# A change to a kernel

A Trainium2 kernel in Tile. Each change is traced through the code before it is run; then its result is given, and at the end why.

## The inputs

From the reference program:

~~~python
D_MODEL = 1024
BATCH = 1
SEQ = 512
DEPTH = 2
N_MEM = 256
NORM_EPS = 1e-6
NEG_INF = -1e30
ATTN_BLOCK = 128
LRU_WIDTH = 1024
LRU_BLOCKS = 16
LRU_BLOCK_DIM = LRU_WIDTH // LRU_BLOCKS
CONV_WIDTH = 4
LRU_C = 8.0
LRU_A_MIN = 0.9
LRU_A_MAX = 0.999
DIL_GROUPS = ((128, 1), (512, 4), (2048, 16))
DIL_HEADS = 4
DIL_HEAD_DIM = 128
DIL_WIDTH = DIL_HEADS * DIL_HEAD_DIM
DIL_QKV = len(DIL_GROUPS) * DIL_WIDTH
MEM_HEADS = 4
MEM_HEAD_DIM = 64
MEM_WIDTH = MEM_HEADS * MEM_HEAD_DIM
NSA_HEADS = 16
NSA_KV_GROUPS = 2
NSA_HEADS_PER_GROUP = NSA_HEADS // NSA_KV_GROUPS
NSA_HEAD_DIM = 64
NSA_WIDTH = NSA_HEADS * NSA_HEAD_DIM
NSA_KV = NSA_KV_GROUPS * NSA_HEAD_DIM
CMP_BLOCK = 32
CMP_STRIDE = 16
SLC_BLOCK = 64
SLC_TOP_N = 8
WIN_SIZE = 512
PHI_HIDDEN = 256
SEL_FORCE = 1e6
N_EVEN = (DEPTH + 1) // 2
N_ODD = DEPTH // 2
HAWK_IN_SPLITS = (LRU_WIDTH, LRU_WIDTH, DIL_QKV, DIL_QKV, DIL_QKV, DIL_WIDTH, MEM_WIDTH, MEM_WIDTH)
HAWK_IN = sum(HAWK_IN_SPLITS)
MEM_LEN = 256
def setup_inputs(seed=0):
    out = dict(first_inputs(seed))
    for name, value in second_inputs(seed + 1).items():
        if name != "x":
            out[name + "_2"] = value
    return out
def setup_inputs(seed=0):
    import zlib
    import numpy as np
    out = dict(_drawn_inputs(seed))
    spreads = {}
    factors = {'hawk_norm': 5.693,
     'hawk_gate_a_b': 8.0,
     'hawk_gate_x_b': 8.0,
     'hawk_mem_norm': 8.0,
     'nsa_norm': 7.273,
     'nsa_pe_k': 8.0,
     'nsa_pe_v': 2.949,
     'nsa_mem_norm': 8.0,
     'mem_2': 3.609,
     'lambda_q1_2': 4.649,
     'lambda_k1_2': 4.924,
     'lambda_q2_2': 8.0,
     'lambda_k2_2': 6.804,
     'diff_subln_g_2': 38.924,
     'w_mem_kv_2': 3.529,
     'w_br_mem_2': 3.528,
     'router_bias_2': 6.895}
    for name, (base, spread) in spreads.items():
        noise = np.random.default_rng([zlib.crc32(name.encode()), seed]).standard_normal(out[name].shape)
        drawn = base * np.exp(spread * noise) if base else spread * noise
        out[name] = __import__('jax').numpy.asarray(drawn.astype(out[name].dtype))
    for name, factor in factors.items():
        out[name] = (out[name] * factor).astype(out[name].dtype)
    return out
~~~

## The kernel

This version passes the check below. Parts that the changes do not touch are left out, as marked.

~~~python
import math
from contextlib import ExitStack, contextmanager
import concourse.bass as bass
import concourse.tile as tile
from concourse import mybir
from concourse.masks import make_identity
F32 = mybir.dt.float32
F32R = mybir.dt.float32r
BF16 = mybir.dt.bfloat16
I32 = mybir.dt.int32
AF = mybir.ActivationFunctionType
OP = mybir.AluOpType
AX = mybir.AxisListType
PSUM = bass.MemoryType.PSUM
DRAM = bass.MemoryType.DRAM
P = 128
T = 512
D = 1024
# ... lines 19 to 28 left out
ALPHA = 4.0 ** 0.25
N_OV = 7
RAW = 6, 2
ORDER = (0, 2, 1, 2, 0, 2, 2, 1, 2, 0, 2, 1)
SLOTS = (16 + N_OV) * P
T2 = (26, 30, 45, 26)
def slopes(n):
    return [float(2.0 ** (-8.0 * (i + 1) / n)) for i in range(n)]
class K:
    def __init__(self, tc, I, es):
        self.tc, self.nc, self.I = tc, tc.nc, I
        pool = lambda name, bufs=1, **kw: es.enter_context(tc.tile_pool(name=name, bufs=bufs, **kw))
# ... lines 41 to 47 stand in the diff
        old = getattr(self, "ph", None), getattr(self, "pp", None), getattr(self, "bufs", None)
        self.bufs = {"t2": t2, "e": e, "r": r, "pj": pj, "ps": ps, "pt": pt, "po": po}
        with self.tc.tile_pool(name=name, bufs=1) as self.ph:
            with self.tc.tile_pool(name=name + "p", bufs=1, space=PSUM) as self.pp:
                yield
        self.ph, self.pp, self.bufs = old
    def t2(self, dt=F32, name="t"):
        return self.ph.tile([P, 512], dt, name=name, tag="t2", bufs=self.bufs["t2"])
    def rt(self, name="r", dt=F32):
# ... lines 57 to 62 left out
    def x2(self):
        return [self.t2(F32, "x") for _ in range(2)]
    def small(self, shape, dt=F32, name="s", bufs=3):
        return self.ph.tile([P] + list(shape), dt, name=name, tag=name, bufs=bufs)
    def pj(self, name="pj"):
        return self.pp.tile([P, 512], F32, name=name, tag="pj", bufs=self.bufs["pj"])
    def ps(self, name="ps"):
        return self.pp.tile([P, 512], F32, name=name, tag="ps", bufs=self.bufs["ps"])
    def pt(self, name="pt"):
        return self.pp.tile([P, 512], F32, name=name, tag="pt", bufs=self.bufs["pt"])
    def po(self, name="po"):
        return self.pp.tile([P, 512], F32, name=name, tag="po", bufs=self.bufs["po"])
    def hi(self, out, src, scale=1.0, bias=None):
        if bias is not None or not isinstance(scale, float):
            self.nc.scalar.activation(out, src, AF.Identity, bias=0.0 if bias is None else bias, scale=scale)
        elif scale == 1.0:
            self.nc.scalar.copy(out, src)
        else:
            self.nc.scalar.activation(out, src, AF.Copy, scale=scale)
    def lo(self, out, src, h, scale=1.0):
        if isinstance(scale, float) and scale == 1.0:
            self.nc.vector.tensor_tensor(out, src, h.bitcast(F32), op=OP.subtract)
        else:
            self.nc.vector.scalar_tensor_tensor(out, src, scale, h.bitcast(F32), op0=OP.mult, op1=OP.subtract)
    def split(self, src, scale=1.0, name="y"):
        h, l = self.t2(F32R, name + "h"), self.t2(F32R, name + "l")
        n = src.shape[-1]
        self.hi(h[:, :n], src, scale)
        self.lo(l[:, :n], src, h[:, :n], scale)
        return h, l
    def chunk(self, pieces, kt=4):
        raw = self.wp.tile([P, 4, 256], F32, name="wr", tag="wr", bufs=4)
        wh = self.wp.tile([P, 4, 256], F32R, name="wh", tag="wh", bufs=3)
        wl = self.wp.tile([P, 4, 256], F32R, name="wl", tag="wl", bufs=3)
        c = 0
        for ap in pieces:
            n = ap.shape[1]
            self.nc.sync.dma_start(raw[:, :kt, c:c + n], ap.rearrange("(k p) c -> p k c", p=P))
            c += n
        self.nc.scalar.copy(wh[:, :kt, :c], raw[:, :kt, :c])
        ins = self.nc.vector.tensor_tensor(wl[:, :kt, :c], raw[:, :kt, :c], wh[:, :kt, :c].bitcast(F32), op=OP.subtract)
        if self.later:
            with self.tc.issue_after(ins.ins):
                self.later.pop()()
        return wh, wl
    def wcols(self, W, c0, n=256, k0=0, kt=8):
        out = []
        for k in range(0, kt, 4):
            m = min(4, kt - k)
            r0 = (k0 + k) * P
            ws = W if isinstance(W, list) else [(W, c0, n)]
            h, l = self.chunk([w[r0:r0 + m * P, a:a + b] for w, a, b in ws], m)
            out += [(h[:, i], l[:, i]) for i in range(m)]
        return out
    def mm3(self, ps, a, b, first, last):
        mm = self.nc.tensor.matmul
        mm(ps, a[0], b[0], start=first, stop=False)
        mm(ps, a[0], b[1], start=False, stop=False)
        mm(ps, a[1], b[0], start=False, stop=last)
    def fm(self, w, x, n=512, cols=2):
        for j in range(cols):
            ps = self.pj()
            for k in range(len(w)):
# ... lines 126 to 135 stand in the diff
        for k in range(len(w)):
            for a, tok in enumerate(toks):
                d = ps[:, a * n:(a + 1) * n]
                end = k == len(w) - 1
                mm(d, tok(x[k][0]), w[k][0][:, :n], start=k == 0 and a == 0, stop=False, skip_group_check=True)
                mm(d, tok(x[k][0]), w[k][1][:, :n], start=False, stop=False, skip_group_check=True)
                mm(d, tok(x[k][1]), w[k][0][:, :n], start=False, stop=end, skip_group_check=True)
    def rsqrt(self, y, v, n):
        nc = self.nc
        t = self.small([16], name="rs")[:, :n]
# ... lines 146 to 155 left out
    def rms(self, x, eps=1e-6):
        nc = self.nc
        s = self.small([5], name="rms")
        out = self.x2()
# ... lines 160 to 162 left out
        nc.vector.tensor_scalar(s[:, 2:3], s[:, 2:3], 1.0 / D, eps, op0=OP.mult, op1=OP.add)
# ... lines 164 to 167 left out
    def features(self, xs, i0, out, g=None, b=None):
        nc = self.nc
        c = slice(i0 * P, (i0 + 2) * P)
        for k in range(0, 8, 2):
            ps = self.pt()
            for u in range(2):
                f = (k + u) % 4 * P
                for a in range(2):
                    nc.tensor.transpose(ps[:, (2 * u + a) * P:(2 * u + a + 1) * P], xs[a][k // 4][:, f:f + P], self.ident)
            for u in range(2):
                if len(out) < 8:
                    out.append(self.xt())
# ... lines 180 to 182 left out
                if b is not None:
                    t = self.t2(F32, "xb")[:, :256]
                    nc.vector.tensor_scalar(t, src, gk, b[:, k + u:k + u + 1], op0=OP.mult, op1=OP.add)
                    self.hi(h, t)
                    self.lo(l, t, h)
                else:
                    self.hi(h, src, gk)
                    self.lo(l, src, h, gk)
    def load_x(self, src, i):
        x = self.x2()
# ... lines 193 to 195 left out
    def constants(self):
        nc, I, cp = self.nc, self.I, self.cp
        self.ident = cp.tile([P, P], F32, name="ident")
        make_identity(nc, self.ident)
# ... lines 200 to 206 left out
        for r in rows:
            src = self.ph.tile([P, P], F32, name=f"vrow{len(self.vec)}")
            n = 0
            for name, a, m in r:
                ap = I[name]
                flat = bass.AP(tensor=ap.tensor, offset=ap.offset + a * P, ap=[[P, m], [1, P]])
# ... lines 213 to 215 left out
            nc.tensor.transpose(ps[:, :n], src[:n], self.ident[:n, :n])
# ... lines 217 to 234 left out
    def mem_x(self, name, gain, halves=None, pair=None):
        nc = self.nc
        def own():
            t = self.t2(F32R, "mx")
            return t[:, :256], t[:, 256:]
        pair = pair or own
        xs = []
        for i in range(2):
            m = (halves or self.x2)()
            for h in range(2):
                nc.sync.dma_start(m[h], self.I[name][0, i * P:(i + 1) * P, h * 512:(h + 1) * 512])
            xs.append(m if gain is None else self.rms(m))
        out = []
        for k in range(8):
            ps = self.pt()
            for i in range(2):
                nc.tensor.transpose(ps[:, i * P:(i + 1) * P], xs[i][k // 4][:, k % 4 * P:(k % 4 + 1) * P], self.ident)
            h, l = pair()
            g = 1.0 if gain is None else gain[:, k:k + 1]
            self.hi(h, ps[:, :256], g)
            self.lo(l, ps[:, :256], h, g)
            out.append((h, l))
        return out
    def mem_kv(self, x, W, hd):
# ... lines 259 to 261 left out
        for c in range(0, kw, 256):
# ... lines 263 to 265 left out
            for j, ps in enumerate(self.fm(w, x, n=256)):
                if hd == 128:
                    self.hi(h[j], ps[:, :256])
                    self.lo(l[j], ps[:, :256], h[j])
# ... lines 270 to 280 left out
        for c in range(0, kw, 256):
            w = self.wcols(W, kw + c)
            ps = self.pj()
            self.tm2(w, x, [lambda v, i=i: v[:, i * P:(i + 1) * P] for i in range(2)], ps)
            for i in range(2):
                nc.scalar.copy(vs[i][:, c:c + 256], ps[:, i * 256:(i + 1) * 256])
        return khs, kls, vs
    def dup(self, ps, hs, ls):
        for a in range(2):
            src = ps[a * 64:(a + 1) * 64]
            for b in range(2):
                self.hi(hs[a][b * 64:(b + 1) * 64], src)
            for b in range(2):
                self.lo(ls[a][b * 64:(b + 1) * 64], src, hs[a][a * 64:(a + 1) * 64])
    def qstack(self, ps, scale, n=512):
        out = []
        for a in range(2):
            q = self.t2(F32R, "q2")
            src = ps[a * 64:(a + 1) * 64, :n]
            hh = q[a * 64:(a + 1) * 64, :n]
            sc = scale[a] if isinstance(scale, list) else scale
            self.hi(hh, src, sc)
            self.lo(q[(1 - a) * 64:(2 - a) * 64, :n], src, hh, sc)
            out.append(q)
        return out
    def scores(self, ps, q, kh, kl, i, n):
        mm = self.nc.tensor.matmul
        c = slice(i * P, (i + 1) * P)
# ... lines 309 to 315 left out
    def softmax_neg(self, e, ps, bias, m, l, scale=1.0):
        nc = self.nc
        nc.vector.tensor_tensor_reduce(out=e, in0=ps, in1=bias, scale=scale, scalar=3e38, op0=OP.add, op1=OP.min,
                                       accum_out=m)
        nc.scalar.activation(e, e, AF.Exp, scale=-1.0, bias=m, accum_out=l)
    def mem_attn(self, q, kv, hd, h, po, half):
# ... lines 322 to 324 left out
        s = self.small([12], name="ms")
# ... lines 326 to 339 left out
        for j in range(2):
            pt = self.pt()
            for i in range(4):
                nc.tensor.transpose(pt[:, i * P:(i + 1) * P], e[:, i * 256 + j * P:i * 256 + (j + 1) * P], self.ident)
            t = self.t2(F32, "pT")
            nc.scalar.copy(t, pt)
            pts.append(t)
        for j in range(2):
            nc.tensor.matmul(po, vs[j][:, h * hd:(h + 1) * hd], pts[j], start=j == 0, stop=j == 1)
    def silu2(self, ps, n=512):
        nc = self.nc
        t = self.t2(F32, "sz")[:, :n]
        nc.scalar.activation(t, ps, AF.Tanh, scale=0.5)
        nc.vector.scalar_tensor_tensor(t, t, 1.0, ps, op0=OP.add, op1=OP.mult)
        return t
    def out_proj(self, y, W, k0, xs):
        nc = self.nc
        for c in range(0, D, 256):
            w = self.wcols(W, c, k0=k0, kt=len(y))
            for i in range(0, 4, 2):
                ps = self.pj()
                self.tm2(w, y, [lambda v, a=a: v[:, (i + a) * P:(i + a + 1) * P] for a in range(2)], ps)
                for a in range(2):
                    x = xs[i + a][c // 512][:, c % 512:c % 512 + 256]
                    nc.vector.tensor_tensor(x, ps[:, a * 256:(a + 1) * 256], x, op=OP.add)
    def out_pairs(self, y, W, k0, xs, scale, after):
        nc = self.nc
        side = iter(())
        for i in range(0, 4, 2):
            for c in range(0, D, 256):
                w = self.wcols(W, c, k0=k0, kt=len(y))
                ps = self.pj()
                self.tm2(w, y, [lambda v, a=a: v[:, (i + a) * P:(i + a + 1) * P] for a in range(2)], ps)
                for a in range(2):
                    t = xs[i + a][c // 512][:, c % 512:c % 512 + 256]
                    nc.vector.scalar_tensor_tensor(t, t, scale, ps[:, a * 256:(a + 1) * 256], op0=OP.mult, op1=OP.add)
                next(side, None)
            side = after(i)
# ... lines 378 to 382 left out
    def hawk(self, x, after, prep):
        nc, I = self.nc, self.I
        W = I["hawk_w_in"][0]
# ... lines 386 to 412 left out
        xs = [self.load_x(I["x"][0], i) for i in range(4)]
# ... lines 414 to 476 left out
    def dilated(self, W, x, sp, sl, nscale, dx, d1, d2):
        nc = self.nc
        st = [self.small([4, 2, 2], name=f"st{g}") for g in range(3)]
# ... lines 480 to 598 left out
        for ps in self.fm(self.wcols(W, c0), x):
# ... lines 600 to 611 left out
        nc, I = self.nc, self.I
        X = []
        for name, ps in (("nsa_pe_k", psk), ("nsa_pe_v", psv)):
# ... lines 615 to 625 left out
    def compress(self, X, out):
        nc, I = self.nc, self.I
        ph = self.pj()
        w1 = {}
        for c in range(4):
            for b, name in enumerate(("nsa_phi_k_w1", "nsa_phi_v_w1")):
                raw = self.wp.tile([P, 4, 256], F32, name="wr", tag="wr", bufs=4)
# ... lines 633 to 641 left out
        pt = self.pt()
        for k in range(2):
            nc.tensor.transpose(pt[:, k * P:(k + 1) * P], h[:, k * P:(k + 1) * P], self.ident)
        hT = self.t2(F32, "hT")
# ... lines 646 to 665 left out
    def nsa(self, x, src, kv, after, prep):
        nc, I, cp = self.nc, self.I, self.ph
        W = I["nsa_w_in"][0]
# ... lines 669 to 679 left out
        for b, ps in enumerate(self.fm(w, x)):
# ... lines 681 to 691 left out
        ps = next(self.fm(self.wcols(W, 1792, 128), x, cols=1))
        gl = self.t2(F32, "gl")
        nc.vector.tensor_copy(gl[:48], ps[:48])
        pt = self.pt()
# ... lines 696 to 733 left out
        xs = [self.load_x(src, i) for i in range(4)]
# ... lines 735 to 738 left out
        for j, ps in enumerate(self.fm(self.wcols(W, c * 256), x)):
            qs += self.qstack(ps, [-0.125 / sl[c * 4 + 2 * j + a] for a in range(2)])
            yield
        for ps in self.fm(self.wcols(W, 1840 + c * 256), x):
# ... lines 743 to 746 left out
    def nsa_head(self, c, a, q, sz, pair, env, yf):
# ... lines 748 to 756 left out
        st = self.small([2, 2, 4], name="nst")
        es = [self.et("ne") for _ in range(2)]
        for i in range(4):
# ... lines 760 to 762 left out
            lo = 32 if i == 3 else 0
# ... lines 764 to 784 left out
        if b:
# ... lines 786 to 788 left out
            for u in range(2):
                nc.scalar.activation(scv[:, :, u], scv[:, :, u], AF.Exp, scale=-sl[h - 1 + u])
# ... lines 791 to 794 left out
        yield
# ... lines 796 to 798 left out
        for br in range(2):
            for grp in ((0,), (1, 3), (2,)):
                pt = self.pt()
                o = 0
                for j in grp:
                    for i in range(j, 4):
                        nc.tensor.transpose(pt[:, o:o + P], es[br][:, off[i] + j * P:off[i] + (j + 1) * P], self.ident)
                        o += P
                t = self.t2(F32, "pT")
                nc.scalar.copy(t[:, :o], pt[:, :o])
# ... lines 809 to 816 left out
        pt = self.pt()
        for i in range(4):
            nc.tensor.transpose(pt[:, i * P:(i + 1) * P], sc[:, i * P:(i + 1) * P], self.ident)
        ptc = self.t2(F32, "ptc")
        nc.scalar.copy(ptc, pt)
# ... lines 822 to 825 left out
        yf.append(t)
    def rope_tables(self):
# ... lines 828 to 834 left out
        for j, f in enumerate(INV_FREQ):
# ... lines 836 to 858 left out
        for j, name in enumerate(("lambda_q1_2", "lambda_k1_2", "lambda_q2_2", "lambda_k2_2")):
            ap = self.I[name]
            nc.sync.dma_start(lq[:, j], bass.AP(tensor=ap.tensor, offset=ap.offset, ap=[[0, P], [1, P]]))
# ... lines 862 to 873 left out
    def rope(self, ps, ip, outs):
# ... lines 875 to 877 left out
        a, b = self.t2(F32, "ro"), self.t2(F32, "rp")
# ... lines 879 to 887 left out
        else:
            for i, o in enumerate(outs):
                v = lambda t: t[:, i * 256:(i + 1) * 256].rearrange("p (h d) -> p h d", h=4)[:, :, None, :].to_broadcast([P, 4, 2, 64])
                nc.vector.tensor_tensor(o.rearrange("p (h u d) -> p h u d", h=4, u=2), v(a), v(b), op=OP.add)
    def diff_proj(self, x, W, c, out):
        nc = self.nc
        def tok(w, ip):
            ps = self.pj()
            self.tm2(w, x, [lambda u, i=i: u[:, i * P:(i + 1) * P] for i in (2 * ip, 2 * ip + 1)], ps)
            return ps
        w = self.wcols(W, 1024 + c * 256)
        kr, qr = [], []
        for ip in range(2):
            t = [self.t2(F32, "kr") for _ in range(2)]
            self.rope(tok(w, ip), ip, t)
            kr += t
            yield
        w = self.wcols(W, c * 256)
        for ip in range(2):
            t = self.t2(F32, "qr")
            self.rope(tok(w, ip), ip, [t])
            qr.append(t)
            if ip == 0:
                ks = []
                for hh in range(4):
                    pt = self.pt()
                    for i in range(4):
                        nc.tensor.transpose(pt[:, i * P:(i + 1) * P], kr[i][:, hh * P:(hh + 1) * P], self.ident)
                    ks.append(self.split(pt, 1.0, "k"))
            yield
        w = self.wcols(W, 2048 + c * 256)
        vt, qs = [], []
        for ip in range(2):
            ps = tok(w, ip)
            v = self.t2(F32, "bv")
            nc.scalar.copy(v, ps)
            vt.append(v.rearrange("p (b c) -> p b c", b=2))
            if ip == 0:
                for pair in range(2):
                    pt = self.pt()
                    for i in range(4):
                        nc.tensor.transpose(pt[:, i * P:(i + 1) * P],
                                            qr[i // 2][:, (i % 2) * 256 + pair * P:(i % 2) * 256 + (pair + 1) * P], self.ident)
                    qs += self.qstack(pt, -0.125)
            else:
                out.append((qs, ks, vt))
            yield
    def diff_head(self, l, b, qkv, gs, ya):
# ... lines 936 to 938 left out
        st = self.small([2, 2, 4], name="dst")
        es = [self.et("be") for _ in range(2)]
        for i in range(4):
            n = (i + 1) * P
            m = max(256, n)
            for u in range(2):
# ... lines 945 to 947 left out
                self.softmax_neg(es[u][:, off[i]:off[i] + n], ps[:, :n], self.cm[:, 384 - i * P:384 - i * P + n],
                                 st[:, 0, u, i:i + 1], st[:, 1, u, i:i + 1])
        nc.vector.reciprocal(st[:, 1], st[:, 1])
        nc.vector.tensor_scalar(st[:, 1, 1], st[:, 1, 1], self.nlam[:, l:l + 1], None, op0=OP.mult)
        for i in range(4):
            o = slice(off[i], off[i] + (i + 1) * P)
            nc.vector.tensor_scalar(es[1][:, o], es[1][:, o], st[:, 1, 1, i:i + 1], None, op0=OP.mult)
            nc.vector.scalar_tensor_tensor(es[0][:, o], es[0][:, o], st[:, 1, 0, i:i + 1], es[1][:, o],
                                           op0=OP.mult, op1=OP.add)
        yield
        pts = {}
        for grp in ((0,), (1, 3), (2,)):
            pt = self.pt()
            t = self.t2(F32, "pT")
            o = 0
            for j in grp:
                for i in range(j, 4):
                    nc.tensor.transpose(pt[:, o:o + P], es[0][:, off[i] + j * P:off[i] + (j + 1) * P], self.ident)
                    pts[j, i] = t[:, o:o + P]
                    o += P
            nc.scalar.copy(t[:, :o], pt[:, :o])
# ... lines 969 to 973 left out
        ss = self.small([2, 4], name="ss")
        on = self.t2(F32, "on")
# ... lines 976 to 983 left out
        yield
        pt = self.pt()
        for i in range(4):
            nc.tensor.transpose(pt[:, i * P:(i + 1) * P], on[:, i * P:(i + 1) * P], self.ident)
        t = self.t2(F32, "yt")
        self.hi(t, pt, gs)
        ya.append(t)
    def diff_attn(self, l, x, W, fill):
        gs = self.small([1], name="gs", bufs=1)
# ... lines 993 to 1005 left out
    def conv_branch(self, l, x, W):
# ... lines 1007 to 1009 left out
        for c in range(2):
            us = []
            for ps in self.fm(self.wcols(W, 4096 + c * 256), x):
                u = self.t2(F32, "cu")
                nc.scalar.copy(u, ps)
                us.append(u)
            vs = []
            for j, ps in enumerate(self.fm(self.wcols(W, 3584 + c * 256), x)):
# ... lines 1018 to 1026 left out
                vs.append(v)
            for j, ps in enumerate(self.fm(self.wcols(W, 3072 + c * 256), x)):
                nc.vector.tensor_tensor(vs[j], vs[j], ps, op=OP.mult)
                y.append(self.split(vs[j]))
        return y
    def mem_branch2(self, kv, x, W):
        y = []
        for c in range(2):
            qs = [self.split(ps, float(128 ** -0.5), "q") for ps in self.fm(self.wcols(W, 4608 + c * 256), x)]
            for a in range(2):
                po = self.po()
                self.mem_attn(qs[a], kv, 128, 2 * c + a, po, 0)
                y.append(self.split(po))
        return y
    def gated(self, y, wb, gates, m):
        nc = self.nc
        for c in range(4):
            ts = gates(c)
            for j, ps in enumerate(self.fm(self.wcols(wb, c * 256, kt=len(y)), y)):
                t = ts[j]
                nc.vector.scalar_tensor_tensor(t, t, 1.0, ps, op0=OP.add, op1=OP.mult)
                if len(m) <= 2 * c + j:
                    m.append(t)
                else:
                    nc.vector.tensor_tensor(m[2 * c + j], m[2 * c + j], t, op=OP.add)
    def gates(self, b, c, x, W, ts):
        for ps in self.fm(self.wcols(W, 5120 + b * D + c * 256), x):
            t = self.t2(F32, "gt")
            self.nc.scalar.activation(t, ps, AF.Tanh, scale=0.5)
            ts.append(t)
            yield ts
# ... lines 1058 to 1070 stand in the diff
    def normal(self, r, st, vector=0):
        for h in range(2):
            if vector:
                self.nc.vector.tensor_scalar(r[h], r[h], st[0], st[1], op0=OP.subtract, op1=OP.mult)
            else:
                self.nc.scalar.activation(r[h], r[h], AF.Identity, scale=st[1], bias=st[2])
    def affine(self, out, n, gb, mul, add):
        for h in range(2):
            mul.tensor_tensor(out[h], n[h], gb[0][h], op=OP.mult)
            add.tensor_tensor(out[h], out[h], gb[1][h], op=OP.add)
    def bcast(self, ap, l=0):
        ts = []
        for h in range(2):
            t = self.t2(F32, "bc")
            self.nc.sync.dma_start(t, bass.AP(tensor=ap.tensor, offset=ap.offset + l * D + h * 512, ap=[[0, P], [1, 512]]))
            ts.append(t)
        return ts
    def block(self, l, x, src, kv, finish):
        nc, I = self.nc, self.I
        W = I["w_in_2"][l]
        halves = lambda t: [t[:, :512], t[:, 512:]]
        vec = lambda name: self.vec[name, 0][:, l * 8:(l + 1) * 8]
        with self.phase(f"mix{l}", t2=T2[2], e=4):
# ... lines 1094 to 1100 left out
            ya = [self.split(t) for t in ya]
# ... lines 1102 to 1106 left out
            mg = [self.split(t, 0.5) for t in m]
            gb = [self.bcast(I["ln1_g_2"], l), self.bcast(I["ln1_b_2"], l)]
            xs = [self.load_x(src, i) for i in range(4)]
# ... lines 1110 to 1113 left out
            self.out_pairs(mg, I["w_out_2"][l], 0, xs, ALPHA, lambda i: self.after_mix(l, xs, i, gb, pl, x1))
            rt = self.route(pl)
            kv = self.mem_kv(mx, I["w_mem_kv_2"][1], 128) if l == 0 else None
        with self.phase(f"moe{l}", t2=T2[3], pj=5, ps=0, pt=3, po=0):
            gb = [self.bcast(I["ln2_g_2"], l), self.bcast(I["ln2_b_2"], l)]
            f = self.moe(l, x1, rt)
# ... lines 1120 to 1122 left out
    def after_mix(self, l, xs, i0, gb, pl, x1):
        nc = self.nc
        vec = lambda name: self.vec[name, 0][:, l * 8:(l + 1) * 8]
        st = [self.ln_stats(xs[i0 + a]) for a in range(2)]
        yield
        for a in range(2):
            self.normal(xs[i0 + a], st[a], a)
        yield
        self.logits(xs[i0:i0 + 2], vec("ln1_g_2"), vec("ln1_b_2"), pl, i0)
        yield
        for a in range(2):
            t = self.x2()
            self.affine(t, xs[i0 + a], gb, nc.gpsimd, nc.gpsimd)
            h, lo = [self.wp.tile([P, D], F32R, name="x1", tag="xt", bufs=8) for _ in range(2)]
            for u in range(2):
                o = slice(u * 512, (u + 1) * 512)
                self.hi(h[:, o], t[u])
                self.lo(lo[:, o], t[u], h[:, o])
            x1[i0 + a] = h, lo
    def moe_constants(self):
# ... lines 1143 to 1149 left out
        self.ov = cp.tile([P, N_OV], F32, name="ov")
        nc.gpsimd.iota(self.ov, pattern=[[1, N_OV]], base=0, channel_multiplier=0, allow_small_or_imprecise_dtypes=True)
# ... lines 1152 to 1157 left out
        nc.gpsimd.memset(self.one16, 1.0)
        self.rb = cp.tile([P, 16], F32, name="rb")
        ap = self.I["router_bias_2"]
        nc.sync.dma_start(self.rb, bass.AP(tensor=ap.tensor, offset=ap.offset, ap=[[0, P], [1, 16]]))
        self.wrt = cp.tile([P, 8, 16], F32, name="wrt")
        nc.sync.dma_start(self.wrt, self.I["w_router_2"].rearrange("(k p) e -> p k e", p=P))
        self.yd = self.dp.tile([SLOTS, D], F32, name="yd")
    def clear_slots(self):
# ... lines 1166 to 1172 stand in the diff
        nc = self.nc
        bc = lambda u: u[:, :, None].to_broadcast([P, 4, 16])
        nc.vector.tensor_reduce(mx, v, axis=AX.X, op=OP.max)
        nc.vector.tensor_tensor(t, v, bc(mx), op=OP.is_equal)
        nc.vector.tensor_tensor(t, t, self.rev[:, None, :].to_broadcast([P, 4, 16]), op=OP.mult)
        m2 = self.small([4], name="fm2")
        nc.vector.tensor_reduce(m2, t, axis=AX.X, op=OP.max)
        nc.vector.tensor_tensor(oh, t, bc(m2), op=OP.is_equal)
    def logits(self, n, g, b, pl, i0):
        nc = self.nc
        xr = []
        for k in range(0, 8, 2):
            pt = self.pt()
            for u in range(2):
                for a in range(2):
                    f = (k + u) % 4 * P
                    nc.tensor.transpose(pt[:, (2 * u + a) * P:(2 * u + a + 1) * P], n[a][(k + u) // 4][:, f:f + P], self.ident)
            t = self.t2(F32, "xr")
            for u in range(2):
                if u:
                    nc.scalar.activation(t[:, 256:], pt[:, 256:], AF.Identity, scale=g[:, k + 1:k + 2], bias=b[:, k + 1:k + 2])
                else:
                    nc.vector.tensor_scalar(t[:, :256], pt[:, :256], g[:, k:k + 1], b[:, k:k + 1], op0=OP.mult, op1=OP.add)
            xr.append(t)
# ... lines 1197 to 1201 left out
    def route(self, pl):
        nc = self.nc
        tt = nc.vector.tensor_tensor
        keep = lambda shape, dt, name: self.wp.tile([P] + shape, dt, name=name, tag=name, bufs=1)
        sc, a, oh1, oh2, sm = [self.small([4, 16], name=f"rt{j}", bufs=1) for j in range(5)]
        q = self.small([4, 4], name="rq", bufs=1)
        bc = lambda v: v[:, :, None].to_broadcast([P, 4, 16])
        v4 = lambda t: t.rearrange("p i (g e) -> p i g e", g=4)
        tt(sc, pl[:, :64].rearrange("p (i e) -> p i e", i=4), self.rb[:, None, :].to_broadcast([P, 4, 16]), op=OP.add)
        self.first_max(sc, oh1, a, q[:, 0])
        tt(sc, sc, bc(q[:, 0]), op=OP.subtract)
        nc.scalar.activation(sc, sc, AF.Exp)
        gm = self.small([4, 4], name="rg", bufs=1)
        nc.vector.tensor_reduce(gm, v4(oh1), axis=AX.X, op=OP.max)
        nc.vector.scalar_tensor_tensor(v4(sm), v4(sc), 1.0, gm[:, :, :, None].to_broadcast([P, 4, 4, 4]), op0=OP.add,
                                       op1=OP.mult)
        nc.vector.scalar_tensor_tensor(sm, oh1, -4.0, sm, op0=OP.mult, op1=OP.add)
        self.first_max(sm, oh2, a, q[:, 1])
        sel = self.small([4, 16], BF16, name="rsel", bufs=1)
        tt(sel, oh1, oh2, op=OP.add)
# ... lines 1222 to 1226 left out
        rank = keep([4, 16], F32, "rank")
        p4 = pp[:, :64].rearrange("p (i e) -> p i e", i=4)
        nc.vector.scalar_tensor_tensor(rank, p4, 1.0, sel, op0=OP.add, op1=OP.mult)
        pos = self.small([4, 16], name="rpos", bufs=1)
        nc.vector.tensor_copy(pos, p4)
        pc = self.po()
        for i in range(4):
            nc.tensor.matmul(pc[:, :16], self.ones, sel[:, i], start=i == 0, stop=i == 3)
        cnt = self.small([4, 16], name="rc", bufs=1)
        nc.vector.tensor_copy(cnt[:, 0], pc[:, :16])
        wv = keep([2, 4], F32, "rw")
        tt(a, oh2, sc, op=OP.mult)
# ... lines 1239 to 1244 stand in the diff
        for lim in (256.5, 384.5):
            nc.vector.tensor_scalar(inc, cnt[:, 0], lim, None, op0=OP.is_gt)
            tt(nov, nov, inc, op=OP.add)
        nc.vector.tensor_tensor_scan(out=inc, data0=self.one16, data1=nov, initial=0.0, op0=OP.mult, op1=OP.add)
        tt(bse, inc, nov, op=OP.subtract)
        nc.vector.tensor_scalar(bse, bse, 128.0, 15.0 * 128.0, op0=OP.mult, op1=OP.add)
        tt(bse, bse, self.e128, op=OP.subtract)
        nc.vector.tensor_scalar(a, pos, 127.5, None, op0=OP.is_gt)
        tt(a, a, bse[:, None, :].to_broadcast([P, 4, 16]), op=OP.mult)
        tt(pos, pos, a, op=OP.add)
        tt(pos, pos, self.e128[:, None, :].to_broadcast([P, 4, 16]), op=OP.add)
        slot, slotf = keep([4, 2], I32, "rslot"), keep([2, 4], F32, "rslotf")
        for j, oh in enumerate((oh1, oh2)):
# ... lines 1258 to 1263 stand in the diff
        nc.vector.tensor_reduce(ebf[:, :N_OV], eb, axis=AX.X, op=OP.add)
        nc.vector.tensor_scalar(ebf[:, :N_OV], ebf[:, :N_OV], 15.0, None, op0=OP.min)
# ... lines 1266 to 1273 stand in the diff
            if self.n % 5 in (0, 2):
# ... lines 1275 to 1294 stand in the diff
            pt = self.pt()
            for u in range(2):
                f = slice((k + u) * P, (k + u + 1) * P)
                for i in range(4):
# ... lines 1299 to 1305 stand in the diff
        oh = self.f4(F32R, "oh").rearrange("p (i a s) -> p i a s", i=4, a=2)
        for a in range(2):
            for i in range(4):
                eng.tensor_scalar(oh[:, i, a], self.iota, rank[:, i, e + a:e + a + 1], None, op0=OP.is_equal)
        return oh.rearrange("p i a s -> p i (a s)")
# ... lines 1311 to 1321 stand in the diff
            self.last_pe = nc.tensor.transpose(pt[:, k * P:(k + 1) * P], hs[:, k * P:(k + 1) * P], self.ident)
        h, lo = self.split(pt, 1.0, "h")
        return [(h[:, k * P:(k + 1) * P], lo[:, k * P:(k + 1) * P]) for k in range(4)]
    def expert_down(self, hT, wd, yrow):
# ... lines 1326 to 1360 stand in the diff
        with tc.If(nov > 0):
            with tc.For_i(0, nov, 1) as b:
# ... lines 1363 to 1377 stand in the diff
                g = self.f4(F32, "yg")
# ... lines 1379 to 1389 stand in the diff
        lam = self.vec["hawk_lambda", 0]
        s = self.ph.tile([P, 5, 8], F32, name="sp")
        a, z, z2, acc, out = [s[:, i] for i in range(5)]
        nc.scalar.activation(a, lam, AF.Abs)
        nc.scalar.activation(a, a, AF.Exp, scale=-1.0)
        nc.vector.tensor_scalar(z, a, 2.0, None, op0=OP.add)
        nc.vector.reciprocal(z, z)
        nc.vector.tensor_tensor(z, z, a, op=OP.mult)
# ... lines 1398 to 1407 left out
def body(tc, I, out, stop=None):
    with ExitStack() as es:
# ... lines 1410 to 1413 left out
        def feed(xs, x, gain, i):
            n = [k.rms(t) for t in xs[i:i + 2]]
            yield n
            k.features(n, i, x, gain)
            yield n
        def after_hawk(x):
            def after(xs, i):
                for a in range(2):
                    k.put(out[0] if stop == "hawk" else mid[0], i + a, xs[i + a])
                return feed(xs, x, vec("nsa_norm"), i)
            return after
        def after_nsa(x):
            def after(xs, i):
                if stop in ("nsa", "nsa1"):
                    for a in range(2):
                        k.put(out[0], i + a, xs[i + a])
                    return
                for n in feed(xs, x, vec("final_norm"), i):
                    yield
                for a in range(2):
                    for h in range(2):
                        nc.gpsimd.tensor_tensor(n[a][h], n[a][h], fg[h], op=OP.mult)
                    k.put(mid[1], i + a, n[a])
            return after
# ... lines 1438 to 1444 stand in the diff
                    k.put(out[0] if stop == "ln1" else mid[2], i + a, f[i + a])
            return after
# ... lines 1447 to 1453 stand in the diff
                else:
                    for h in range(2):
                        nc.vector.scalar_tensor_tensor(t[h], t[h], st[0], gb[0][h], op0=OP.subtract, op1=OP.mult)
                        nc.vector.scalar_tensor_tensor(t[h], t[h], st[1], gb[1][h], op0=OP.mult, op1=OP.add)
                k.put(out[0], i + a, t)
        src = mid[0]
        x = []
        if stop and stop.endswith("1"):
            src = I["hawk_out"][0]
            with k.phase("pre", t2=40, e=2, r=2):
# ... lines 1464 to 1468 left out
                xs = [k.load_x(src, i) for i in range(4)]
                for i in range(0, 4, 2):
                    n = [k.rms(t) for t in xs[i:i + 2]] if stop == "nsa1" else xs[i:i + 2]
# ... lines 1472 to 1476 left out
        else:
            with k.phase("hawk", t2=T2[0], e=4, r=11):
                xs = [k.load_x(I["x"][0], i) for i in range(4)]
                k.constants()
                for i in range(0, 4, 2):
                    for _ in feed(xs, x, vec("hawk_norm"), i):
                        pass
                x2 = []
                half = lambda: [k.rt("ml") for _ in range(2)]
                def pair():
                    t = k.rt("mx", F32R)
                    return t[:, :256], t[:, 256:]
                mx = k.hawk(x, after_hawk(x2), lambda: k.mem_x("mem", vec("nsa_mem_norm"), half, pair))
# ... lines 1490 to 1492 left out
                x = x2
        if stop == "first1":
            src1 = src
        else:
            with k.phase("nsa", t2=T2[1], e=5, r=6):
                fg = k.bcast(I["final_norm"])
                x2 = []
                half = lambda: [k.rt("ml") for _ in range(2)]
# ... lines 1501 to 1507 left out
                mx = k.nsa(x, src, kv, after_nsa(x2), lambda: k.mem_x("mem_2", None, half, pair))
# ... lines 1509 to 1512 left out
                x = x2
        for l in range(2):
            x2 = []
            kv = k.block(l, x, src1, kv, final if l else between(x2))
# ... lines 1517 to 1519 left out
            x = x2
def kernel(**inputs):
    import numpy as np
    import concourse.bacc as bacc
    from concourse.bass_utils import run_bass_kernel_spmd
    nc = bacc.Bacc("TRN2", target_bir_lowering=False, num_devices=1)
    arrays, I = {}, {}
    for name, v in inputs.items():
        a = np.ascontiguousarray(v)
        arrays["in_" + name] = a
        I[name] = nc.dram_tensor("in_" + name, a.shape, mybir.dt.from_np(a.dtype), kind="ExternalInput").ap()
# ... lines 1531 to 1535 left out
~~~

## The check

Each version is built for the chip and then run in the instruction-level simulator with its race detector on. The run must end, and the outputs must be finite and agree with the reference within bounds. A version can fail by a data race, a semaphore race, a deadlock, NaN or inf, wrong values, a read of memory that it has not written, or a refusal by the build. The simulator fills memory that was never written with NaN and refuses most reads of bytes that still belong to an earlier tile. Tile gives a tile its slot at its first write; tiles of one tag take their slots in the order in which the code first writes them, while other ready work may be reordered; a deadlock over slots is found when the kernel is built.

## Change 1, to the kernel above

~~~diff
--- before.py
+++ after.py
@@ -41,7 +41,7 @@
         self.cp = pool("const")
         self.wp = pool("work")
         self.dp = pool("dram", space=DRAM)
-        self.n = 0
+        self.n = self.m = 0
         self.later = []
     @contextmanager
     def phase(self, name, t2, e=0, r=0, pj=3, ps=2, pt=2, po=1):
@@ -126,10 +126,10 @@
                 self.mm3(ps[:, :n], [v[:, j * P:(j + 1) * P] for v in w[k]], [v[:, :n] for v in x[k]],
                          k == 0, k == len(w) - 1)
             yield ps
-    def tm(self, w, x, tok, ps):
-        n = ps.shape[-1]
-        for k in range(len(w)):
-            self.mm3(ps, [tok(v) for v in x[k]], [v[:, :n] for v in w[k]], k == 0, k == len(w) - 1)
+    def tm(self, w, x, ps):
+        n = len(x)
+        for k, wk in enumerate(w):
+            self.mm3(ps, x[k], wk, k == 0, k == n - 1)
     def tm2(self, w, x, toks, ps):
         n = ps.shape[-1] // len(toks)
         mm = self.nc.tensor.matmul
@@ -1058,13 +1058,13 @@
     def gate_fill(self, x, W, ts):
         for c in range(4):
             yield from self.gates(0, c, x, W, ts)
-    def ln_stats(self, r):
+    def ln_stats(self, r, eps=1e-5):
         nc = self.nc
         s = self.small([20], name="ln")
         for h in range(2):
             nc.vector.bn_stats(s[:, h * 6:(h + 1) * 6], r[h])
         nc.vector.bn_aggr(s[:, 12:14], s[:, 0:12].rearrange("p (h c) -> p h c", h=2))
-        nc.vector.tensor_scalar(s[:, 14:15], s[:, 13:14], 1e-5, None, op0=OP.add)
+        nc.vector.tensor_scalar(s[:, 14:15], s[:, 13:14], eps, None, op0=OP.add)
         self.rsqrt(s[:, 15:16], s[:, 14:15], 1)
         nc.vector.scalar_tensor_tensor(s[:, 16:17], s[:, 12:13], -1.0, s[:, 15:16], op0=OP.mult, op1=OP.mult)
         return s[:, 12:13], s[:, 15:16], s[:, 16:17]
@@ -1166,7 +1166,7 @@
         nc = self.nc
         z = self.rt("zero")
         nc.gpsimd.memset(z, 0.0)
-        blocks = [self.yd[i * P:(i + 1) * P] for i in range(16, 16 + N_OV)]
+        blocks = [self.yd[i * P:(i + 1) * P] for i in range(15, 16 + N_OV)]
         self.later = [lambda d=d: nc.gpsimd.dma_start(d.rearrange("p (h c) -> p h c", h=2),
                                                       z[:, None, :].to_broadcast([P, 2, 512])) for d in blocks]
     def first_max(self, v, oh, t, mx):
@@ -1239,6 +1239,7 @@
         nc.vector.tensor_reduce(wv[:, 1], a, axis=AX.X, op=OP.add)
         nc.vector.tensor_scalar(wv[:, 0], wv[:, 1], 1.0, None, op0=OP.add)
         nc.vector.reciprocal(wv[:, 0], wv[:, 0])
+        nc.vector.tensor_scalar(wv[:, 0], wv[:, 0], 1.0 / ALPHA, None, op0=OP.mult)
         tt(wv[:, 1], wv[:, 1], wv[:, 0], op=OP.mult)
         nov, inc, bse = cnt[:, 1], cnt[:, 2], cnt[:, 3]
         nc.vector.tensor_scalar(nov, cnt[:, 0], 128.5, None, op0=OP.is_gt)
@@ -1258,6 +1259,10 @@
             tt(a, oh, pos, op=OP.mult)
             nc.vector.tensor_reduce(slotf[:, j], a, axis=AX.X, op=OP.add)
             nc.vector.tensor_copy(slot[:, :, j], slotf[:, j])
+        wl, w1 = keep([4], F32, "rwl"), self.small([4], name="rw1", bufs=1)
+        tt(wl, oh1[:, :, 15], wv[:, 0], op=OP.mult)
+        tt(w1, oh2[:, :, 15], wv[:, 1], op=OP.mult)
+        tt(wl, wl, w1, op=OP.add)
         eb = self.small([N_OV, 16], name="reb", bufs=1)
         tt(eb, inc[:, None, :].to_broadcast([P, N_OV, 16]), self.ov[:, :, None].to_broadcast([P, N_OV, 16]), op=OP.is_le)
         ebf = self.small([8], name="rebf", bufs=1)
@@ -1266,8 +1271,8 @@
         nc.vector.tensor_copy(ebf[:, 7:8], inc[:, 15:16])
         ovi = keep([8], I32, "rovi")
         nc.vector.tensor_copy(ovi, ebf)
-        return slot, slotf, rank, wv, ovi
-    def wrows(self, ap, kt):
+        return slot, slotf, rank, wv, wl, ovi
+    def wload(self, ap, kt):
         out = []
         for k in range(0, kt, 2):
             self.n += 1
@@ -1275,20 +1280,28 @@
                 raw = self.wp.tile([P, 2, 512], F32, name="wr", tag="wr", bufs=4)
             else:
                 raw = self.ph.tile([P, 2, 512], F32, name="mr", tag="mr", bufs=RAW[0])
-            if self.n % 2:
+            self.nc.sync.dma_start(raw, ap[k * P:(k + 2) * P].rearrange("(k p) c -> p k c", p=P))
+            out.append(raw)
+        return out
+    def wsplit(self, raws):
+        for raw in raws:
+            self.m += 1
+            if self.m % 2:
                 wh = self.wp.tile([P, 2, 512], F32R, name="wh", tag="wh", bufs=3)
                 wl = self.wp.tile([P, 2, 512], F32R, name="wl", tag="wl", bufs=3)
             else:
                 wh = self.ph.tile([P, 2, 512], F32R, name="mh", tag="mh", bufs=RAW[1])
                 wl = self.ph.tile([P, 2, 512], F32R, name="ml", tag="ml", bufs=RAW[1])
-            self.nc.sync.dma_start(raw, ap[k * P:(k + 2) * P].rearrange("(k p) c -> p k c", p=P))
             self.nc.scalar.copy(wh, raw)
             self.nc.vector.tensor_tensor(wl, raw, wh.bitcast(F32), op=OP.subtract)
-            out += [(wh[:, i], wl[:, i]) for i in range(2)]
-        return out
+            for i in range(2):
+                yield wh[:, i], wl[:, i]
+    def wrows(self, ap, kt):
+        for k in range(0, kt, 2):
+            yield from self.wsplit(self.wload(ap[k * P:], 2))
     def f4(self, dt=F32R, name="f4"):
         return self.ph.tile([P, D], dt, name=name, tag="f4", bufs=6)
-    def expert_in(self, xs, oh, n):
+    def expert_in(self, xs, oh, n, wide=False):
         nc = self.nc
         xT = []
         for k in range(0, 8, 2):
@@ -1299,7 +1312,13 @@
                     for part in range(2):
                         nc.tensor.matmul(pt[:, u * n:(u + 1) * n], xs[i][part][:, f], oh[:, i], start=i == 0 and part == 0,
                                          stop=i == 3 and part == 1)
-            h, lo = self.split(pt[:, :2 * n], 1.0, "xg")
+            if wide:
+                w = self.f4(F32R, "xg")
+                h, lo = w[:, :512], w[:, 512:]
+                self.hi(h[:, :2 * n], pt[:, :2 * n])
+                self.lo(lo[:, :2 * n], pt[:, :2 * n], h[:, :2 * n])
+            else:
+                h, lo = self.split(pt[:, :2 * n], 1.0, "xg")
             xT += [(h[:, u * n:(u + 1) * n], lo[:, u * n:(u + 1) * n]) for u in range(2)]
         return xT
     def expert_slots(self, rank, e, eng):
@@ -1311,11 +1330,10 @@
     def expert_up(self, xT, wg, wu):
         nc = self.nc
         pg, pu = self.pj(), self.pj()
-        whole = lambda v: v
-        self.tm(self.wrows(wg, 8), xT, whole, pg)
+        self.tm(wg, xT, pg)
         hs = self.t2(F32, "hs")
         nc.scalar.activation(hs, pg, AF.Silu)
-        self.tm(self.wrows(wu, 8), xT, whole, pu)
+        self.tm(wu, xT, pu)
         nc.vector.tensor_tensor(hs, hs, pu, op=OP.mult)
         pt = self.pt()
         for k in range(4):
@@ -1326,35 +1344,50 @@
         nc = self.nc
         for c in range(2):
             py = self.pj()
-            self.tm(self.wrows(wd[:, c * 512:(c + 1) * 512], 4), hT, lambda v: v, py)
+            self.tm(self.wrows(wd[:, c * 512:(c + 1) * 512], 4), hT, py)
             yo = self.t2(F32, "yo")
             nc.scalar.copy(yo, py)
             nc.scalar.dma_start(yrow[:, c * 512:(c + 1) * 512], yo)
     def moe(self, l, xs, rt):
         nc, I, tc = self.nc, self.I, self.tc
-        slot, slotf, rank, wv, ovi = rt
+        slot, slotf, rank, wv, wl, ovi = rt
         W = [I[n][l] for n in ("w_exp_gate_2", "w_exp_up_2", "w_exp_down_2")]
-        xT = self.expert_in(xs, self.expert_slots(rank, 0, nc.vector), 256)
+        oh = self.expert_slots(rank, 0, nc.vector)
+        xT = self.expert_in(xs, oh, 256)
         hT = None
-        for e in range(16):
-            if e % 2 == 0:
-                nx = self.expert_in(xs, self.expert_slots(rank, e + 2, nc.gpsimd), 256) if e < 14 else None
+        f = []
+        for e in range(15):
+            if e % 2 == 0 and e < 14:
+                oh = self.expert_slots(rank, e + 2, nc.gpsimd)
+                nx = self.expert_in(xs, oh, 256)
             o = e % 2 * P
-            h2 = self.expert_up([[v[:, o:o + P] for v in t] for t in xT], W[0][e], W[1][e])
+            h2 = self.expert_up([[v[:, o:o + P] for v in t] for t in xT], self.wrows(W[0][e], 8), self.wrows(W[1][e], 8))
+            if e == 13:
+                after = self.last_pe
+            if e == 14:
+                for i in range(4):
+                    with tc.issue_after(after.ins):
+                        f.append(self.x2())
+                        for h in range(2):
+                            o = slice(h * 512, (h + 1) * 512)
+                            nc.gpsimd.tensor_tensor(f[i][h], xs[i][0][:, o].bitcast(F32), xs[i][1][:, o].bitcast(F32), op=OP.add)
             if e:
                 self.expert_down(hT, W[2][e - 1], self.yd[(e - 1) * P:e * P])
             hT = h2
             if e % 2:
                 xT = nx
-        self.expert_down(hT, W[2][15], self.yd[15 * P:16 * P])
-        f = []
+        self.expert_down(hT, W[2][14], self.yd[14 * P:15 * P])
+        wg, wu = self.wload(W[0][15], 8), self.wload(W[1][15], 8)
+        pt = self.pt()
         for i in range(4):
-            with tc.issue_after(self.last_pe.ins):
-                f.append(self.x2())
-                for h in range(2):
-                    o = slice(h * 512, (h + 1) * 512)
-                    nc.gpsimd.tensor_tensor(f[i][h], xs[i][0][:, o].bitcast(F32), xs[i][1][:, o].bitcast(F32), op=OP.add)
-                    nc.scalar.activation(f[i][h], f[i][h], AF.Copy, scale=ALPHA)
+            nc.tensor.transpose(pt[:, i * P:(i + 1) * P], oh[:, i, P:].bitcast(F32), self.ident)
+        ct = self.t2(F32R, "ct")
+        nc.scalar.copy(ct, pt)
+        pw = self.pt()
+        for i in range(4):
+            nc.tensor.matmul(pw[:, :1], oh[:, i, P:].bitcast(F32), wl[:, i:i + 1], start=i == 0, stop=i == 3)
+        ws = self.small([1], name="ws", bufs=1)
+        nc.vector.tensor_copy(ws, pw[:, :1])
         cur = self.small([P], name="cur", bufs=1)
         nc.vector.tensor_scalar(cur, self.iota, 16.0 * P - 1.0, None, op0=OP.add)
         nov = nc.values_load(ovi[0:1, 7:8], min_val=0, max_val=N_OV)
@@ -1363,15 +1396,16 @@
                 ev = nc.values_load(ovi[0:1, bass.ds(b, 1)], engines=[mybir.EngineType.SP], min_val=0, max_val=15)
                 row = b * P + 16 * P
                 we = [w[bass.ds(ev, 1)].rearrange("o k c -> (o k) c") for w in W]
-                oh = self.f4(F32R, "oh").rearrange("p (i a s) -> p i a s", i=4, a=2)
+                ob = self.f4(F32R, "oh").rearrange("p (i a s) -> p i a s", i=4, a=2)
                 for i in range(4):
-                    nc.vector.tensor_scalar(oh[:, i, 1], cur, slotf[:, 0, i:i + 1], None, op0=OP.is_equal)
-                    nc.vector.scalar_tensor_tensor(oh[:, i, 0], cur, slotf[:, 1, i:i + 1], oh[:, i, 1].bitcast(F32),
+                    nc.vector.tensor_scalar(ob[:, i, 1], cur, slotf[:, 0, i:i + 1], None, op0=OP.is_equal)
+                    nc.vector.scalar_tensor_tensor(ob[:, i, 0], cur, slotf[:, 1, i:i + 1], ob[:, i, 1].bitcast(F32),
                                                    op0=OP.is_equal, op1=OP.add)
                 nc.vector.tensor_scalar(cur, cur, float(P), None, op0=OP.add)
-                xT = self.expert_in(xs, oh.rearrange("p i a s -> p i (a s)"), 256)
-                xT = [[v[:, :P] for v in t] for t in xT]
-                self.expert_down(self.expert_up(xT, we[0], we[1]), we[2], self.yd[bass.ds(row, P)])
+                xo = self.expert_in(xs, ob.rearrange("p i a s -> p i (a s)"), 256, True)
+                xo = [[v[:, :P] for v in t] for t in xo]
+                self.expert_down(self.expert_up(xo, self.wrows(we[0], 8), self.wrows(we[1], 8)), we[2],
+                                 self.yd[bass.ds(row, P)])
         gs = []
         for i in range(4):
             for j in range(2):
@@ -1379,11 +1413,24 @@
                 nc.gpsimd.indirect_dma_start(out=g, out_offset=None, in_=self.yd,
                                              in_offset=bass.IndirectOffsetOnAxis(ap=slot[:, i, j:j + 1], axis=0))
                 gs.append(g)
+        hT = self.expert_up([[v[:, P:] for v in t] for t in xT], self.wsplit(wg), self.wsplit(wu))
         for i in range(4):
             for j in range(2):
                 for h in range(2):
                     nc.vector.scalar_tensor_tensor(f[i][h], gs[2 * i + j][:, h * 512:(h + 1) * 512], wv[:, j, i:i + 1],
                                                    f[i][h], op0=OP.mult, op1=OP.add)
+        y = []
+        for c in range(2):
+            py = self.pj()
+            self.tm(self.wrows(W[2][15][:, c * 512:(c + 1) * 512], 4), hT, py)
+            y.append(self.split(py, ws, "yl"))
+        for p in range(0, 4, 2):
+            for h in range(2):
+                for i in range(p, p + 2):
+                    ps = self.pj()
+                    for part in range(2):
+                        nc.tensor.matmul(ps, ct[:, i * P:(i + 1) * P], y[h][part], start=part == 0, stop=part == 1)
+                    nc.vector.tensor_tensor(f[i][h], f[i][h], ps, op=OP.add)
         return f
     def softplus_neg(self):
         nc = self.nc
@@ -1438,7 +1485,7 @@
         def between(x):
             def after(f, i, gb, g, b):
                 for t in f[i:i + 2]:
-                    k.normal(t, k.ln_stats(t))
+                    k.normal(t, k.ln_stats(t, 1e-5 / ALPHA ** 2))
                 k.features(f[i:i + 2], i, x, g, b)
                 for a in range(2):
                     k.affine(f[i + a], f[i + a], gb, nc.gpsimd, nc.gpsimd)
@@ -1447,7 +1494,7 @@
         def final(f, i, gb, g, b):
             for a in range(2):
                 t = f[i + a]
-                st = k.ln_stats(t)
+                st = k.ln_stats(t, 1e-5 / ALPHA ** 2)
                 if i + a < 3:
                     k.normal(t, st)
                     k.affine(t, t, gb, nc.vector, nc.gpsimd)
~~~

### Trace

1. Hunks in order.
 - Init: new counter `self.m`, zeroed beside `self.n`.
 - `tm`: drops `tok`, takes a generator `w`, `n = len(x)`.
 - `ln_stats`: `eps` argument.
 - `clear_slots`: zeroes yd blocks 15..22 instead of 16..22.
 - `route`: `wv` scaled by 1/ALPHA; new work tile `rwl` [P,4], small `rw1`; the tuple gains `wl`.
 - `wrows` is cut into `wload` (tags `wr`, `mr`; counter `n`) and `wsplit` (tags `wh`/`wl`, `mh`/`ml`; counter `m`).
 - `expert_in`: `wide` puts the split into `f4`.
 - `expert_up`: receives weight iterables.
 - `moe`: expert 15 leaves the main loop. Its gate and up rows are loaded before the overflow loop and split after it; its down projection and a one-hot combine (`ct`, `ws`) follow.
 - `between`/`final`: eps divided by ALPHA squared.

2. `tm`. `xT` gets 2 entries for each of 4 trips, so `len(x)` is 8; `wrows(wg, 8)` yields 4 × 2 = 8 pairs. Trip 0 has start, trip 3 neither flag, trip 7 stop. For down, `hT` has 4 entries and `wrows(..., 4)` yields 4. Each `wk` is `(wh[:, i], wl[:, i])`, [P,512] against a 512-wide `ps`. `wload(ap[k * P:], 2)` reads rows kP to (k+2)P. The flags and shapes agree.

3. Scaling. Does dropping `AF.Copy, scale=ALPHA` change the values? `f` becomes x + y/ALPHA, through `wv` times `1.0 / ALPHA`. LayerNorm of a vector divided by ALPHA with eps/ALPHA² equals the old one. `wv[:, 1]` is multiplied by the already scaled `wv[:, 0]`, so both weights carry the factor. Both callers on `f`, `between` and `final`, pass the new eps. Values are kept.

4. Block 15 of yd. Who writes it before the gather? Nothing in `moe` now does; `blocks` starts at 15, so a zero DMA is queued through `self.later`, popped one per `chunk`. Eight pops are needed, and the printed branches alone make far more than eight `chunk` calls. Gathered rows of expert 15's first 128 slots are then 0, finite, and their real value comes from the combine. Overflow tokens of expert 15 have ranks beyond 128 and miss the one-hot, so nothing is counted twice.

5. Combine operands. `oh` returns as [P,4,256]; `oh[:, i, P:]` is expert 15 when the last call was `e + 2 = 14` at e = 12. The transpose gives slot by token; `ct` F32R [P,512] is the stationary operand, `y[h][part]` F32R the moving one, N = 512, one bank. `pw[:, :1]` sums token weights into slots in one group of four matmuls. `split(py, ws, ...)` passes a [P,1] scale: `hi` takes the activation path and `lo` the scalar_tensor_tensor path. These close.

6. `f4` slots, 6. Across the loop only the body lives: `ob` plus four `xg`, 5; the old `oh` had its last read in the `pw` matmuls before the loop. After the loop eight `yg` tiles need 6 slots; the seventh waits for the first additions on VectorE, which follow `expert_up`. That call takes no `f4`, so no cycle arises there.

7. `t2` slots, 26. Held across the loop: `gb` 4, `f` 8, `xT` 8 and `ct` 1, together 21. The body needs `hs`, `h`, `lo` and `yo`: 25. It fits on the printed lines.

8. `wr`/`mr` slots across the loop. Do the eight raws loaded before it leave the body any? `wload` picks by `if self.n % 5 in (0, 2)`: `wr` with `bufs=4`, otherwise `mr` with `RAW[0]` = 6. Counting `n` from 0: one expert takes 4 gate, 4 up and 2 × 2 down, 12. Up runs for e = 0..14 and down for 0..14 (fourteen inside, one by `self.expert_down(hT, W[2][14], ...)`), so n = 180 before `wg, wu = self.wload(W[0][15], 8), self.wload(W[1][15], 8)`.
 Layer 0: n = 181..188, residues 1,2,3,4,0,1,2,3. `wr` is taken at 182, 185 and 187: 3 of 4. `mr` takes 5 of 6. One slot of each is left, and the body, traced once with n = 189..200, loads and splits piece by piece, so it proceeds.

9. Layer 1. After the loop, `wsplit` does not touch `n`, and the last down adds 4: 201..204. The next layer adds 180: 384. The preload uses 385..392, residues 0,1,2,3,4,0,1,2. `wr` is taken at 385, 387, 390 and 392: 4 of 4. `mr` takes 386, 388, 389 and 391: 4 of 6. The body then runs n = 393 (3, `mr`), 394 (4, `mr`), 395 (0, `wr`). The write to that `wr` tile needs one of four slots, all held by expert 15's raws.

10. Can those slots be freed sooner? Their only readers are `self.nc.scalar.copy(wh, raw)` and the subtraction in `self.wsplit(wg), self.wsplit(wu)`, called after the loop. Could these be pulled ahead? They first write `wh`/`wl` and `mh`/`ml` tiles, tags that the body also writes earlier in code order, and first writes of one tag keep code order. So the release follows the loop body, while the body waits for the release. Gate piece 2 of the overflow expert never gets its raw tile: a cycle over slots, found at build.
 The runtime count `nov` does not matter, because the body is scheduled whatever its trip count.

11. What could alter the residue? Only a left-out line that changes `self.n`. The printed `chunk` takes `wr` without touching it, and no printed line outside `wload` increments it. Over the five possible starting residues, only a preload starting at residue 0 fills all four `wr` slots; the others take 3, leaving one. With the printed start of 0, layer 1 begins at exactly that residue.

12. PSUM: `pj` 5 and `pt` 3 banks make 8; `pw` and `pt` are evacuated before the loop, so no bank is held over it. The issue_after anchor `after` is set at e = 13 and used at e = 14, so it exists.

13. Weighing: arithmetic, the zeroed block, the combine and the other tags close. The one fault is the `wr` tag in layer 1, four raws held over a loop whose third load needs a fifth slot. It is met at build, before any value exists. The forecast is a deadlock over slots, less sure only because left-out lines might move `self.n`.

Verdict before the run: it deadlocks (chance of passing: 17 in 100).

### Result

The version deadlocked.

~~~text
DeadlockException: Deadlock detected!
Tile mr_18960 (needed by I-18845, BassTileConditionalBlock from kernel.py::1394) is waiting for a slot of tag 'mr' (without tag= or offset=, a tile's tag is its name) of pool 'moe0' (bufs=6); only 5 of that tag's slots are held (by mr_18799, mr_18803, mr_18805, mr_18809, mr_18813), but this control-flow block can't start until as many are free as its body uses.
If the tiles on a line above must be live at the same time, raise bufs= for their tag or give some of them another tag.
  line 1579, in kernel: with tile.TileContext(nc) as tc:
~~~

## Trying a fix

The control-flow block of pool `moe0` needs free `mr` slots; five of its 6 are held. That is layer 0, so step 8 wrongly let it proceed: the block reserves its body's slots before starting. The body's n = 189..200 takes `mr` seven times (capped at 6) and `wr` five times (capped at 4). The line `wg, wu = self.wload(...)` holds five `mr` and three `wr`, read only by `wsplit` after the block. Block and release wait for each other; `wr` has the same slip. A repair can give preload and body disjoint tags. Loading after the loop would drop the preload, and eight extra slots cost 32 KiB per partition. Six `mr` slots divided into four `er` and two `mr` cost nothing: `wr` and `er` hold the preload, `mr` serves the body.

~~~diff
--- before.py
+++ after.py
@@ -43,4 +43,5 @@
         self.dp = pool("dram", space=DRAM)
         self.n = self.m = 0
+        self.ring = "wr", "er", "wr", "er", "mr"
         self.later = []
     @contextmanager
@@ -1277,8 +1278,9 @@
         for k in range(0, kt, 2):
             self.n += 1
-            if self.n % 5 in (0, 2):
+            tag = self.ring[self.n % len(self.ring)]
+            if tag == "wr":
                 raw = self.wp.tile([P, 2, 512], F32, name="wr", tag="wr", bufs=4)
             else:
-                raw = self.ph.tile([P, 2, 512], F32, name="mr", tag="mr", bufs=RAW[0])
+                raw = self.ph.tile([P, 2, 512], F32, name=tag, tag=tag, bufs=4 if tag == "er" else RAW[0] - 4)
             self.nc.sync.dma_start(raw, ap[k * P:(k + 2) * P].rearrange("(k p) c -> p k c", p=P))
             out.append(raw)
@@ -1378,5 +1380,7 @@
                 xT = nx
         self.expert_down(hT, W[2][14], self.yd[14 * P:15 * P])
+        ring, self.ring = self.ring, ("wr", "er")
         wg, wu = self.wload(W[0][15], 8), self.wload(W[1][15], 8)
+        self.ring = "mr",
         pt = self.pt()
         for i in range(4):
@@ -1407,4 +1411,5 @@
                 self.expert_down(self.expert_up(xo, self.wrows(we[0], 8), self.wrows(we[1], 8)), we[2],
                                  self.yd[bass.ds(row, P)])
+        self.ring = ring
         gs = []
         for i in range(4):
~~~

Eight preloads alternate over four `wr` and four `er` slots whatever the value of `n`, and the body uses only the two `mr` slots, which are free when the block starts. The raw tiles keep their total space. The remaining risk is another tag that the message hid: `t2` then stands at 21 held plus five body tiles, exactly 26, and `f4` at five of 6. A left-out line that holds one more `t2` tile would deadlock again. Chance of passing: 77 in 100.

The patched version passed the check.

The pass confirms that the reserved slots were the fault and that disjoint tags cure it; the patched version was not run on a chip. The preload before the loop stays. The overflow body gives up depth: its twelve loads share two `mr` slots, where `wr` and `mr` had ten. No run tested separately the restoring of `self.ring`, or how little `t2` and `f4` space the forecast leaves.

## Why change 1 failed

The rule comes from the message: "this control-flow block can't start until as many are free as its body uses". A tile held over the block by a reader behind it, and not used in the body, counts against that demand, in each tag, however the body would reuse its slots. In the kernel before the change `wrows` loaded and split each raw at once, so none was held across the block.

On a chip. The build stops while the instructions are being ordered, so no program exists and nothing reaches a chip.

The trace in hindsight. Steps 8 to 10 were right in outline, raws held over the block by readers behind it, but picked the wrong layer and tag.

Step 7 counts one `yo`, but `expert_down` writes one for each of two `c`. The body takes five `t2` tiles, which with the 21 held makes 26 and not 25; its conclusion that they fit still holds.

Step 8 is false at "so it proceeds", though its counts of held slots are right.

Step 11 counts rightly, but what it lets follow is false: "leaving one" does not save the other residues. Each of those starts also holds five `mr`, and the body needs more than the one left.

Step 13 is false: "The one fault is the `wr` tag in layer 1". The message reports `mr` in `moe0`.

Step 10 lets the block start and stop at "Gate piece 2"; by the message the block cannot start at all. Its reason why the release follows the body holds: the first writes of one tag keep code order.

To carry over. When tiles are written ahead of a `tc.If`/`tc.For_i` block and read behind it but not used in it, add, for each tag, the slots they hold across the block to all the slots that its body uses (at most `bufs`), not to one at a time. With held tiles that the body itself uses left out of the held ones, the sum must not exceed the tag's `bufs` if something, such as the order of first writes of one tag here, keeps the readers behind the block.
